# A change to a kernel

A Trainium2 kernel in Tile for eight cores. Each change is traced through the code before it is run; then its result is given, and at the end why.

## The inputs

From the reference program:

~~~python
D_MODEL = 1024
BATCH = 1
SEQ = 256
DEPTH = 2
RET_HEADS = 4
RET_QK_DIM = D_MODEL // RET_HEADS
RET_V_DIM = 2 * RET_QK_DIM
RET_QK_TOTAL = RET_HEADS * RET_QK_DIM
RET_V_TOTAL = RET_HEADS * RET_V_DIM
RET_IN_COLS = 2 * RET_QK_TOTAL + 2 * RET_V_TOTAL
RET_CHUNK = 128
ROPE_BASE = 10000.0
CONV_WIDTH = 3
D_FF = 7 * D_MODEL // 2
N_EXPERTS = 8
TOP_K = 2
NORM_EPS = 1e-6
kernel_name = "hybrid_retention_shortconv_moe"
_drawn_inputs = setup_float32
def setup_float32(seed: int = 0) -> dict:
    key = jax.random.key(0)
    ks = jax.random.split(key, 24)
    def w(k, shape, fan_in):
        return jax.random.normal(k, shape, jnp.float32) * (fan_in ** -0.5)
    def gain(k):
        return 1.0 + 0.02 * jax.random.normal(k, (D_MODEL,), jnp.float32)
    return {
        "x": jax.random.normal(ks[0], (BATCH, SEQ, D_MODEL), jnp.float32),
        "norm_mix0": gain(ks[1]),
        "ret_w_in": w(ks[2], (D_MODEL, RET_IN_COLS), D_MODEL),
        "ret_w_out": w(ks[3], (RET_V_TOTAL, D_MODEL), RET_V_TOTAL),
        "norm_ffn0": gain(ks[4]),
        "ffn_w_gate": w(ks[5], (D_MODEL, D_FF), D_MODEL),
        "ffn_w_up": w(ks[6], (D_MODEL, D_FF), D_MODEL),
        "ffn_w_down": w(ks[7], (D_FF, D_MODEL), D_FF),
        "norm_mix1": gain(ks[8]),
        "conv_w_in": w(ks[9], (D_MODEL, 3 * D_MODEL), D_MODEL),
        "conv_w": w(ks[10], (CONV_WIDTH, D_MODEL), CONV_WIDTH),
        "conv_w_out": w(ks[11], (D_MODEL, D_MODEL), D_MODEL),
        "norm_ffn1": gain(ks[12]),
        "moe_router": w(ks[13], (D_MODEL, N_EXPERTS), D_MODEL),
        "moe_w_gate": w(ks[14], (N_EXPERTS, D_MODEL, D_FF), D_MODEL),
        "moe_w_up": w(ks[15], (N_EXPERTS, D_MODEL, D_FF), D_MODEL),
        "moe_w_down": w(ks[16], (N_EXPERTS, D_FF, D_MODEL), D_FF),
        "norm_final": gain(ks[17]),
    }
def setup_float32(seed=0):
    import zlib
    import numpy as np
    out = dict(_drawn_inputs(seed))
    spreads = {}
    factors = {}
    for name, (base, spread) in spreads.items():
        noise = np.random.default_rng([zlib.crc32(name.encode()), seed]).standard_normal(out[name].shape)
        drawn = base * np.exp(spread * noise) if base else spread * noise
        out[name] = __import__('jax').numpy.asarray(drawn.astype(out[name].dtype))
    for name, factor in factors.items():
        out[name] = (out[name] * factor).astype(out[name].dtype)
    return out
def setup_inputs():
    return {k: jnp.asarray(v).astype(jnp.bfloat16) for k, v in setup_float32(0).items()}
~~~

## The kernel

This version passes the check below. Parts that the changes do not touch are left out, as marked.

~~~python
import numpy as np
import ml_dtypes
from concourse import mybir
import concourse.bass as bass
BF = mybir.dt.bfloat16
HF = mybir.dt.float16
F32 = mybir.dt.float32
I32 = mybir.dt.int32
U32 = mybir.dt.uint32
ALU = mybir.AluOpType
ACT = mybir.ActivationFunctionType
AX = mybir.AxisListType
CORES = ("core_a", "core_b", "hbm")
EPS = 1e-6
SYNC = mybir.DependencyInfo(mybir.DependencyClass.Sync, mybir.DependencyReason.DATA)
D = 1024
FF = 3584
def input_shard_spec():
    return {
        "ret_w_out": (CORES, None),
        "norm_ffn0": (CORES,),
        "ffn_w_gate": (None, CORES),
# ... lines 23 to 32 left out
def _tables():
    d = 256
    inv = 10000.0 ** (-np.arange(0, d, 2, dtype=np.float64) / d)
    ang = inv[:, None] * np.arange(256, dtype=np.float64)[None, :]
    rope = np.concatenate([np.cos(ang), np.sin(ang)], axis=1)
    lg = np.log(1.0 - 2.0 ** (-5.0 - np.arange(4, dtype=np.float64)))
    diff = np.arange(256)[None, :] - np.arange(128)[:, None]
    dec = np.where(diff[None] >= 0, np.exp(np.maximum(diff, 0)[None] * lg[:, None, None]), 0.0) / 16.0
    dec = np.repeat(dec, 2, axis=0).reshape(8 * 128, 256)
    hot = np.zeros((8, 128, 16), np.float32)
    for r in range(8):
        hot[r, :, r] = 1.0
        hot[r, :, 8] = r
    sel = np.zeros((8, 8, 128), np.float32)
    for r in range(8):
        h = r // 2
        sel[r, 2 * h:2 * h + 2] = 1.0 / 512
    bf = ml_dtypes.bfloat16
    return rope.astype(bf), dec.astype(bf), hot.reshape(8 * 128, 16), sel.reshape(64, 128).astype(bf)
def kernel(tc, ins, outs):
    nc = tc.nc
    tabs = [nc.inline_tensor(t, name=f"tab{i}") for i, t in enumerate(_tables())]
    with tc.sbuf_pool(name="persist", bufs=1) as P, tc.sbuf_pool(name="big", bufs=1) as BP:
        bufs = [
            P.tile([128, 2, 8, 128], BF, name="rX"),
            P.tile([128, 2, 8, 128], BF, name="gX"),
            P.tile([128, 8, 2, 128], BF, name="h3all"),
            P.tile([8, 256], BF, name="ssr"),
            P.tile([8, 256], F32, name="ss1"),
            P.tile([8, 256], F32, name="ss2"),
            P.tile([128, 8, 18], F32, name="lgr"),
        ]
        with tc.collective(replica_groups=[list(range(8))], shared_outs=[t[:] for t in bufs], sems=26) as cc:
            with tc.manual_schedule():
                _body(tc, ins, outs[0], cc, P, BP, bufs, tabs)
def _body(tc, ins, out, cc, P, BP, bufs, tabs):
    nc = tc.nc
    V, S, G, T, Y = nc.vector, nc.scalar, nc.gpsimd, nc.tensor, nc.sync
    x = ins["x"]
    sems = list(cc.sems)
    rX, gX, h3all, ssr, ss1, ss2, lgr = bufs
    rope_d, dec_d, hot_d, sel_d = tabs
    def quarters(t):
        v = t[:].rearrange("p a b c -> p (a b c)")
        return [v[:, q * 512:(q + 1) * 512].rearrange("p (r f) -> p r f", r=8) for q in range(4)]
    mr, fin = quarters(rX), quarters(gX)
    WGU = 16384
    E0 = 7 * WGU
    R4, R5, R6 = 4 * WGU, 5 * WGU, 6 * WGU
    place = {
        "wq": E0, "wro": E0 + 16384, "wfg": E0 + 20480, "wfd": E0 + 34816, "wci": E0 + 43008, "wco": E0 + 49152,
        "t1": R6, "t2": R6 + 2048, "gt": R6 + 4096, "sg": R6 + 6144, "qk": R6 + 8192, "diag": R6 + 10240,
        "rb0": R6 + 11264, "mask": R6 + 12288, "junk": R6 + 13312, "dec2": R6 + 15360,
        "x_sb": R5, "xT": R5 + 4096, "v": R5 + 8192, "osq": R5 + 9216, "aT": R5 + 10240, "orb": R5 + 11264,
        "rope": R5 + 12288, "dec": R5 + 13312, "sT": R5 + 13824, "orow": R5 + 14592, "xo": R5 + 15104,
        "tg": E0 + 1024, "ts": E0 + 3072, "hh": E0 + 5120, "h1g": E0, "rb1": E0 + 8192,
        "r2": E0 + 9216, "cg": E0 + 10240, "u": E0 + 11264, "yv": E0 + 12320, "yb": E0 + 13344, "yT": E0 + 14368,
        "h3s": E0 + 14880, "lgs": E0 + 15392,
        "xg": E0 + 7168, "xTo": E0 + 13344, "gfr": E0 + 47104, "hT": E0, "wd0": E0 + 16384, "wd1": E0 + 30720, "wd2": 0, "wd3": WGU, "hgf": E0 + 45056, "yt": E0 + 49152,
    }
    def sb(shape, dt, name, bufs=1, tag=None):
        if name in place:
            return BP.tile(shape, dt, name=name, offset=place[name], tag=name, bufs=bufs)
        return P.tile(shape, dt, name=name, tag=tag or name, bufs=bufs)
    def xch(dst, src, **kw):
        sem = sems.pop(0)
        inc = cc.remote_dma_broadcast_einops(dst, src, remote_sem=sem, **kw)
        cc.wait_inc(sem, inc, acquire=[dst])
    def a2a(dst, src):
        xch(dst, src, rearrange="R P S F -> S P R F")
    def ag(dst, src):
        xch(dst, src, repeat="R p f -> S p R f")
    def ag_rows(dst, src):
        xch(dst, src, repeat="R p f -> S (R p) f")
    WINDOW = 6
    queue = []
    def ld(dst, src):
        i = Y.dma_start(out=dst, in_=src)
        if len(queue) >= WINDOW:
            tc.add_manual_dep(i.ins, queue[-WINDOW].name, SYNC, reason="bounded prefetch queue")
        queue.append(i.ins)
    x_src = x[0].rearrange("(h p) d -> p h d", p=128)
    x_sb = sb([128, 2, 1024], BF, "x_sb")
    gl0 = sb([8, 128], BF, "gl0")
    gl = sb([13, 128], BF, "gl")
    for h in range(2):
        Y.dma_start(out=x_sb[:, h, :], in_=x_src[:, h, :])
    S.dma_start(out=gl0[:], in_=ins["norm_mix0"].rearrange("(k p) -> k p", p=128))
    S.dma_start(out=gl[0:8, :], in_=ins["norm_ffn1"].rearrange("(k p) -> k p", p=128))
    S.dma_start(out=gl[8:9, :], in_=ins["norm_ffn0"].rearrange("(o d) -> o d", o=1))
    S.dma_start(out=gl[9:10, :], in_=ins["norm_mix1"].rearrange("(o d) -> o d", o=1))
    S.dma_start(out=gl[10:13, :], in_=ins["conv_w"][:, :])
    pid = Y.partition_id()
    hd = pid // 2
    wq = sb([128, 8, 1024], BF, "wq")
    win = ins["ret_w_in"].rearrange("(k p) c -> p k c", p=128)
    rope = sb([128, 2, 256], BF, "rope")
    dec = sb([128, 256], BF, "dec")
    sel = sb([8, 128], BF, "sel")
    xo = sb([128, 2, 128], BF, "xo")
    wro = sb([128, 2, 1024], BF, "wro")
    wfg = sb([128, 8, 896], BF, "wfg")
    wfd = sb([112, 4, 1024], BF, "wfd")
    wci = sb([128, 8, 384], BF, "wci")
    wco = sb([128, 1024], BF, "wco")
    rtr = sb([128, 8], BF, "rtr")
    hot = sb([128, 16], F32, "hot")
    offs = [1024 + hd * 256, hd * 256, 2048 + pid * 256, 4096 + pid * 256]
    for j, o in enumerate(offs):
        for kh in range(2):
# ... lines 143 to 145 left out
        if j == 1:
            Y.dma_start(out=dec[:], in_=dec_d[bass.ds(pid * 128, 128), :])
    for e in range(2):
        Y.dma_start(out=wro[:, e, :], in_=ins["ret_w_out"][e * 128:(e + 1) * 128, :])
    Y.dma_start(out=sel[:], in_=sel_d[bass.ds(pid * 8, 8), :])
    Y.dma_start(out=xo[:], in_=x_src[:, :, bass.ds(pid * 128, 128)])
    gsrc = ins["ffn_w_gate"].rearrange("(k p) c -> p k c", p=128)
    usrc = ins["ffn_w_up"].rearrange("(k p) c -> p k c", p=128)
    for k in range(8):
        ld(wfg[:, k, 0:448], gsrc[:, k, :])
        ld(wfg[:, k, 448:896], usrc[:, k, :])
    for kk in range(4):
        for j in range(2):
            ld(wfd[:, kk, j * 512:(j + 1) * 512], ins["ffn_w_down"][kk * 112:(kk + 1) * 112, j * 512:(j + 1) * 512])
    wcs = ins["conv_w_in"].rearrange("(k p) c -> p k c", p=128)
    for j in (1, 2, 0):
        for kh in range(4):
            ld(wci[:, kh * 2:kh * 2 + 2, j * 128:(j + 1) * 128], wcs[:, kh * 2:kh * 2 + 2, bass.ds(j * 1024 + pid * 128, 128)])
    for e in range(2):
        ld(wco[:, e * 512:(e + 1) * 512], ins["conv_w_out"][:, e * 512:(e + 1) * 512])
    ld(rtr[:], ins["moe_router"][:, :])
    ld(hot[:], hot_d[bass.ds(pid * 128, 128), :])
    wgs = ins["moe_w_gate"][0].rearrange("(k p) f -> p k f", p=128)
    wus = ins["moe_w_up"][0].rearrange("(k p) f -> p k f", p=128)
    wgu = []
    def load_gu(c):
        t = BP.tile([128, 8, 2, 512], BF, name=f"wgu{c}", offset=c * WGU, tag=f"wgu{c}")
        wgu.append(t)
        for k in range(8):
            ld(t[:, k, 0, :], wgs[:, k, c * 512:(c + 1) * 512])
            ld(t[:, k, 1, :], wus[:, k, c * 512:(c + 1) * 512])
    for c in range(5):
        load_gu(c)
    ident = sb([128, 128], BF, "ident")
    identf = sb([128, 128], F32, "identf")
    ident8 = sb([128, 128], BF, "ident8")
    upper = sb([128, 128], BF, "upper")
    ones = sb([128, 128], BF, "ones")
    onesf = sb([128, 128], F32, "onesf")
# ... lines 185 to 190 left out
    G.affine_select(out=identf[:], in_=identf[:], compare_op=ALU.not_equal, fill=1.0, base=0, pattern=[[-1, 128]], channel_multiplier=1)
    V.tensor_copy(ident[:], identf[:])
    V.memset(epst[:], EPS)
    V.memset(onesf[:], 1.0)
    V.memset(ones[:], 1.0)
    V.memset(onesd[:], 1.0 / D)
    G.memset(upper[:], 0.0)
    G.affine_select(out=upper[:], in_=upper[:], compare_op=ALU.is_ge, fill=1.0, base=0, pattern=[[-1, 128]], channel_multiplier=1)
    G.iota(iota[:], pattern=[[1, 256]], base=0, channel_multiplier=0, allow_small_or_imprecise_dtypes=True)
    G.tensor_scalar(ident8[:], identf[:], 0.125, None, op0=ALU.mult)
    scr = sb([128, 1], F32, "scr")
    def rsqrt(o, i, scale=1.0):
        S.activation(o, i, ACT.Abs_reciprocal_sqrt, scale=scale, bias=epst[:])
    def preload(f):
        S.activation(scr[:], epst[:], f)
    xTo = sb([128, 256], F32, "xTo")
    xg = sb([128, 256], F32, "xg")
    h1T = sb([128, 256], F32, "h1T")
    h2T = sb([128, 256], F32, "h2T")
    h3T = sb([128, 256], F32, "h3T")
    hg = sb([128, 256], BF, "hg")
    sqT = sb([128, 256], F32, "sqT")
    ssrow = sb([1, 256], F32, "ssrow")
    rbc = sb([128, 256], F32, "rbc")
    gfin = sb([128, 1024], BF, "gfin")
    g8 = sb([128, 24], F32, "g8")
    rtg = sb([128, 8], F32, "rtg")
    with tc.psum_pool(name="pw", bufs=1) as PW:
        psa = tc.psum_pool(name="psa", bufs=7)
        PS = psa.__enter__()
        wt = PW.tile([128, 512], F32, name="wt")
        def ps():
            return PS.tile([128, 512], F32, name="ps", tag="ps")
        def psb():
            return PS.tile([128, 1024], BF, name="psb", tag="ps")
        def warm(n):
            for _ in range(n):
                T.matmul(wt[:], zer[:, 0:128], zer[:], start=True, stop=True)
# ... lines 229 to 231 left out
        ssq = sb([128, 2], F32, "ssq")
        rt = sb([128, 2], F32, "rt")
        rt2 = sb([128, 2], F32, "rt2")
        junk = sb([128, 1024], BF, "junk")
        xT = sb([128, 8, 256], BF, "xT")
        pts = [psb(), psb()]
        def xtr(h):
            for k in range(8):
                T.transpose(pts[k // 4][:, (k % 4) * 256 + h * 128:(k % 4) * 256 + h * 128 + 128], x_sb[:, h, k * 128:(k + 1) * 128], ident[:])
        xtr(0)
        S.activation(junk[:], x_sb[:, 0, :], ACT.Square, accum_out=ssq[:, 0:1])
        pg = psb()
        T.transpose(pg[:, 0:8], gl0[:], ident[0:8, 0:8])
        V.tensor_copy(g8[:, 0:8], pg[:, 0:8])
        xtr(1)
        for k in range(8):
# ... lines 248 to 250 left out
            else:
                V.tensor_scalar(xT[:, k, :], src, g8[:, k:k + 1], None, op0=ALU.mult)
        S.activation(junk[:], x_sb[:, 1, :], ACT.Square, accum_out=ssq[:, 1:2])
        rsqrt(rt[:], ssq[:], 1.0 / D)
        preload(ACT.Silu)
        diag = sb([128, 256], F32, "diag")
        G.tensor_tensor(rt2[:], rt[:], rt[:], op=ALU.mult)
        for h in range(2):
            G.tensor_scalar(diag[:, h * 128:(h + 1) * 128], identf[:], rt[:, h:h + 1], None, op0=ALU.mult)
        def proj(col, pdst, c0):
            for k in range(8):
                T.matmul(pdst[:, c0:c0 + 256], wq[:, k, col:col + 128], xT[:, k, :], start=(k == 0), stop=(k == 7))
        qk = sb([128, 2, 2, 256], BF, "qk")
        t1 = sb([128, 2, 256], F32, "t1")
        t2 = sb([128, 2, 256], F32, "t2")
        cos = rope[:, 0:1, :].to_broadcast([128, 2, 256])
        sin = rope[:, 1:2, :].to_broadcast([128, 2, 256])
        rb0 = sb([128, 256], F32, "rb0")
        mask = sb([128, 256], F32, "mask")
        dec2 = sb([128, 128], F32, "dec2")
        for w in range(2):
# ... lines 272 to 277 left out
            V.tensor_tensor(qk[:, w, 0, :], t1[:, 0, :], t2[:, 1, :], op=ALU.subtract)
            V.tensor_tensor(qk[:, w, 1, :], t1[:, 1, :], t2[:, 0, :], op=ALU.add)
        v = sb([128, 2, 256], BF, "v")
        pv_ = ps()
        for h in range(2):
            for k in range(8):
                T.matmul(pv_[:, h * 256:(h + 1) * 256], xT[:, k, h * 128:(h + 1) * 128], wq[:, k, 512:768], start=(k == 0), stop=(k == 7))
        S.copy(v[:], pv_[:].rearrange("p (a b) -> p a b", a=2))
        pr = ps()
        T.matmul(pr[:, 0:256], onesf[:], diag[:], start=True, stop=True)
        S.copy(rb0[:], pr[:, 0:256])
        G.tensor_tensor(mask[:], dec[:], rb0[:], op=ALU.mult)
        G.tensor_tensor(dec2[:], dec[:, 0:128], rb0[:, 128:256], op=ALU.mult)
        pS = ps()
        for dt in range(2):
            T.matmul(pS[:, 0:256], qk[:, 0, dt, 0:128], qk[:, 1, dt, :], start=(dt == 0), stop=(dt == 1))
        for dt in range(2):
            T.matmul(pS[:, 256:384], qk[:, 0, dt, 128:256], qk[:, 1, dt, 128:256], start=(dt == 0), stop=(dt == 1))
        sT = sb([128, 384], BF, "sT")
        V.scalar_tensor_tensor(sT[:, 0:256], pS[:, 0:256], rt2[:, 0:1], mask[:], op0=ALU.mult, op1=ALU.mult)
        V.scalar_tensor_tensor(sT[:, 256:384], pS[:, 256:384], rt2[:, 1:2], dec2[:], op0=ALU.mult, op1=ALU.mult)
        pgt = ps()
        for dt in range(2):
            proj(768 + dt * 128, pgt, dt * 256)
        gt = sb([128, 2, 256], F32, "gt")
        sg = sb([128, 2, 256], F32, "sg")
        V.tensor_tensor(gt[:], pgt[:].rearrange("p (a b) -> p a b", a=2), rb0[:].unsqueeze(1).to_broadcast([128, 2, 256]), op=ALU.mult)
        S.activation(sg[:], gt[:], ACT.Silu)
# ... lines 306 to 309 left out
        H = [slice(0, 128), slice(128, 256)]
# ... lines 311 to 327 left out
        sgo = sb([128, 2, 8, 128], BF, "sgo", tag="b4")
        orb = sb([128, 256], F32, "orb")
        def banks():
            return [ps(), ps()]
        def col(pp_, r):
            return pp_[r // 4][:, (r % 4) * 128:(r % 4 + 1) * 128]
        def v4(t):
            return t[:].rearrange("p (a b) -> p a b", a=4)
        def bc(t, h, n, parts=128):
            return t[0:parts, H[h]].unsqueeze(1).to_broadcast([parts, n, 128])
        pyo = []
# ... lines 339 to 344 left out
        ptx = psb()
# ... lines 346 to 350 left out
        S.activation(xg[:], ptx[:, 0:256], ACT.Copy, scale=g8[:, 16:17])
# ... lines 352 to 358 left out
        for c in range(5, 7):
            load_gu(c)
        warm(5)
        def psum8(h):
            p = ps()
            for r in range(8):
                T.matmul(p[:, 0:128], ident[:], rX[:, h, r, :], start=(r == 0), stop=(r == 7))
            return p
        def ssum(hT_, dst_ss, h):
            S.activation(sqT[:, H[h]], hT_[:, H[h]], ACT.Square)
            p = ps()
            T.matmul(p[0:1, 0:128], onesf[:, 0:1], sqT[:, H[h]], start=True, stop=True)
            S.copy(ssrow[:, H[h]], p[0:1, 0:128])
            ag_rows(dst_ss[:, H[h]], ssrow[:, H[h]])
        def rstd(dst, ss, h):
            p2 = ps()
            T.matmul(p2[:, 0:128], onesd[:], ss[:, H[h]], start=True, stop=True)
            rsqrt(dst[:, H[h]], p2[:, 0:128])
        def res1(h):
            p = psum8(h)
            V.scalar_tensor_tensor(hg[:, H[h]], p[:, 0:128], g8[:, 16:17], xg[:, H[h]], op0=ALU.mult, op1=ALU.add)
            ag(gX[:, h], hg[:, H[h]])
            V.tensor_tensor(h1T[:, H[h]], p[:, 0:128], xTo[:, H[h]], op=ALU.add)
        h1g = sb([128, 256], F32, "h1g")
# ... lines 383 to 386 left out
        V.tensor_scalar(h1g[:], h1T[:], g8[:, 17:18], None, op0=ALU.mult)
        warm(3)
        hh = sb([112, 2, 4, 128], HF, "hh")
        tgs = {}
        def gu(h, mm):
            pgu = ps()
            for j in range(2):
                m = mm * 2 + j
                for w in range(2):
                    c = w * 448 + m * 112
                    for k in range(8):
                        T.matmul(pgu[0:112, (j * 2 + w) * 128:(j * 2 + w + 1) * 128], wfg[:, k, c:c + 112], gX[:, h, k, :],
                                 start=(k == 0), stop=(k == 7))
            tgs[h, mm] = pgu[0:112, :].rearrange("p (j w f) -> p j w f", j=2, w=2)
        def act(h, mm):
            pv4 = tgs[h, mm]
            tg = sb([112, 2, 128], F32, "tg", bufs=2)
            ts_ = sb([112, 2, 128], F32, "ts", bufs=2)
            V.tensor_tensor(tg[:], pv4[:, :, 0, :], bc(rbc, h, 2, 112), op=ALU.mult)
            S.activation(ts_[:], tg[:], ACT.Silu)
            V.tensor_tensor(hh[:, h, mm * 2:mm * 2 + 2, :], ts_[:], pv4[:, :, 1, :], op=ALU.mult)
        sg2 = sb([128, 2, 8, 128], BF, "sg2", tag="b4")
        def evac8(dst, py):
            S.copy(dst[:, 0:4, :], v4(py[0]))
            V.tensor_copy(dst[:, 4:8, :], v4(py[1]))
        def down(h):
            py = banks()
            for r in range(8):
                for k in range(4):
                    T.matmul(col(py, r), wfd[:, k, r * 128:(r + 1) * 128], hh[:, h, k, :], start=(k == 0), stop=(k == 3))
            evac8(sg2[:, h], py)
            a2a(rX[:, h], sg2[:, h])
        def res2(h):
            p = psum8(h)
            V.tensor_tensor(h2T[:, H[h]], p[:, 0:128], rbc[:, H[h]], op=ALU.mult)
            V.scalar_tensor_tensor(hg[:, H[h]], h2T[:, H[h]], g8[:, 17:18], h1g[:, H[h]], op0=ALU.mult, op1=ALU.add)
            ag(gX[:, h], hg[:, H[h]])
            V.tensor_tensor(h2T[:, H[h]], h2T[:, H[h]], h1T[:, H[h]], op=ALU.add)
        gu(0, 0)
        rstd(rbc, ss1, 0)
        rstd(rbc, ss1, 1)
        preload(ACT.Silu)
        act(0, 0)
        gu(0, 1)
# ... lines 431 to 440 left out
        rb1 = sb([128, 256], F32, "rb1")
# ... lines 442 to 446 left out
        yT = sb([128, 256], BF, "yT")
        G.memset(u[:, 0:2], 0.0)
        sg3 = sb([128, 2, 8, 128], BF, "sg3", tag="b4")
        def conv_in(h):
            pc = ps()
            for j in (1, 2, 0):
                for k in range(8):
                    T.matmul(pc[:, j * 128:(j + 1) * 128], wci[:, k, j * 128:(j + 1) * 128], gX[:, h, k, :], start=(k == 0), stop=(k == 7))
            return pc
        def conv_mid(h, pc):
            hs = H[h]
            b0 = h * 128
            V.tensor_tensor(r2[:, hs], rb1[:, hs], rb1[:, hs], op=ALU.mult)
            V.tensor_tensor(cg[:, hs], pc[:, 128:256], r2[:, hs], op=ALU.mult)
            V.tensor_tensor(u[:, b0 + 2:b0 + 130], cg[:, hs], pc[:, 256:384], op=ALU.mult)
            V.tensor_scalar(yv[:, hs], u[:, b0 + 2:b0 + 130], g8[:, 20:21], None, op0=ALU.mult)
            V.scalar_tensor_tensor(yv[:, hs], u[:, b0 + 1:b0 + 129], g8[:, 19:20], yv[:, hs], op0=ALU.mult, op1=ALU.add)
            V.scalar_tensor_tensor(yv[:, hs], u[:, b0:b0 + 128], g8[:, 18:19], yv[:, hs], op0=ALU.mult, op1=ALU.add)
            V.tensor_tensor(yb[:, hs], pc[:, 0:128], rb1[:, hs], op=ALU.mult)
            V.tensor_tensor(yT[:, hs], yv[:, hs], yb[:, hs], op=ALU.mult)
        def conv_out(h):
            py = banks()
            for r in range(8):
                T.matmul(col(py, r), wco[:, r * 128:(r + 1) * 128], yT[:, H[h]], start=True, stop=True)
            evac8(sg3[:, h], py)
            a2a(rX[:, h], sg3[:, h])
        pcA = conv_in(0)
        rstd(rb1, ss2, 0)
# ... lines 475 to 480 left out
        rstd(rb1, ss2, 1)
# ... lines 482 to 509 left out
        psa.__exit__(None, None, None)
        psb_ = tc.psum_pool(name="psb", bufs=1, reuse_waits="tile")
        PB = psb_.__enter__()
        def ps():
            return PB.tile([128, 512], F32, name="ps", tag="ps", bufs=2)
        def psb():
            return PB.tile([128, 1024], BF, name="psb", tag="ps", bufs=2)
        dd = [PB.tile([128, 512], F32, name=f"dd{i}") for i in range(5)]
        for t in dd:
            T.matmul(t[:], zer[:, 0:128], zer[:], start=True, stop=True)
        warm(6)
        lg = sb([128, 18], F32, "lg")
# ... lines 522 to 545 left out
        pos = sb([128, 2], F32, "pos")
# ... lines 547 to 558 left out
        def dyn(ap):
            return ap.shape_from_register(sr)
# ... lines 561 to 573 left out
        wd = [sb([128, 28, 256], BF, f"wd{q}") for q in range(2)]
        hT = sb([128, 28, 256], BF, "hT")
        wds = ins["moe_w_down"][0].rearrange("(k p) d -> p k d", p=128)
        def load_wd(q):
            for k2 in range(14):
                ld(wd[q][:, k2 * 2:k2 * 2 + 2, :], wds[:, k2 * 2:k2 * 2 + 2, q * 256:(q + 1) * 256])
        gfr = sb([1, 1024], BF, "gfr")
        Y.dma_start(out=gfr[:], in_=ins["norm_final"].rearrange("(o d) -> o d", o=1))
# ... lines 582 to 626 left out
        hgf = sb([128, 2, 1024], BF, "hgf")
        sqs = sb([128, 2, 4], F32, "sqs")
        jk = sb([128, 256], BF, "jk")
        def reduce_gather(q):
            h4 = sb([128, 64], BF, "h4", bufs=2)
            with nc.allow_low_precision(reason="bf16 hidden state"):
                V.tensor_reduce(h4[:], mr[q].rearrange("p r f -> p f r"), axis=AX.X, op=ALU.add)
            ag(fin[q], h4[:])
        def post(q, eng):
            fv = fin[q].rearrange("p r (h j) -> p h r j", h=2)
            for h in range(2):
                S.activation(jk[:].rearrange("p (r j) -> p r j", r=8), fv[:, h], ACT.Square, accum_out=sqs[:, h, q:q + 1])
                eng.tensor_tensor(hgf[:, h, q * 256:(q + 1) * 256].rearrange("p (r j) -> p r j", r=8), fv[:, h],
                                  gfin[:, q * 256:(q + 1) * 256].rearrange("p (r j) -> p r j", r=8), op=ALU.mult)
        snds = {}
        def down_mm(q, ks):
            pyy = dd[3:5] if q % 2 else dd[0:2]
            for k in ks:
                for dt in range(2):
                    T.matmul(dyn(pyy[dt][:, 0:256]), wd[q][:, k, dt * 128:(dt + 1) * 128],
                             dyn(hT[:, k, :]), start=(k == 0), stop=(k == 27))
        def down_evac(q):
            pyy = dd[3:5] if q % 2 else dd[0:2]
            yt = sb([128, 2, 256], BF, "yt", bufs=2)
            S.copy(yt[:, 0, :], pyy[0][:, 0:256])
            V.tensor_copy(yt[:, 1, :], pyy[1][:, 0:256])
            return yt
        def turn(yt):
            pt = psb()
            for st in range(2):
                for dt in range(2):
                    T.transpose(pt[:, st * 256 + dt * 128:st * 256 + dt * 128 + 128], yt[:, dt, st * 128:(st + 1) * 128], ident[:])
            y = sb([128, 2, 256], BF, "y", bufs=2)
            V.tensor_copy(y[:, 0, :], pt[:, 0:256])
            S.copy(y[:, 1, :], pt[:, 256:512])
            return y
        def scatter(q, y):
            snd = sb([128, 8, 64], BF, "snd", bufs=2)
            po = ps()
            for h in range(2):
                T.matmul(po[:, h * 256:(h + 1) * 256], ident8[:], h3all[:, 2 * q:2 * q + 2, h, :], start=True, stop=False)
                for st in range(2):
                    T.matmul(po[:, h * 256:(h + 1) * 256], gs[:, st, h * 128:(h + 1) * 128], y[:, st, :], start=False, stop=(st == 1))
            sv = snd[:].rearrange("p s (h j) -> p s h j", h=2)
            for h in range(2):
                src = po[:, h * 256:(h + 1) * 256].rearrange("p (s j) -> p s j", s=8)
                if h:
                    S.copy(sv[:, :, h, :], src)
                else:
                    V.tensor_copy(sv[:, :, h, :], src)
            a2a(mr[q], snd[:])
        down_mm(0, range(28))
        yt = down_evac(0)
        for q in range(1, 4):
# ... lines 681 to 684 left out
            down_mm(q, range(20, 28))
            yt = down_evac(q)
# ... lines 687 to 690 left out
        scatter(3, turn(yt))
# ... lines 692 to 696 left out
        sf = sb([128, 2], F32, "sf")
        V.tensor_reduce(sf[:], sqs[:], axis=AX.X, op=ALU.add)
        rsqrt(sf[:], sf[:], 1.0 / D)
        V.tensor_scalar(hgf[:, 0, :], hgf[:, 0, :], sf[:, 0:1], None, op0=ALU.mult)
        Y.dma_start(out=out[0, 0:128, :], in_=hgf[:, 0, :])
        V.tensor_scalar(hgf[:, 1, :], hgf[:, 1, :], sf[:, 1:2], None, op0=ALU.mult)
        S.dma_start(out=out[0, 128:256, :], in_=hgf[:, 1, :])
        psb_.__exit__(None, None, None)
~~~

## The check

Each version is built for the chip and then run in the instruction-level simulator with its race detector on. The run must end, and the outputs must be finite and agree with the reference within bounds. A version can fail by a data race, a semaphore race, a deadlock, NaN or inf, wrong values, a read of memory that it has not written, or a refusal by the build. The simulator fills memory that was never written with NaN and refuses most reads of bytes that still belong to an earlier tile. Tile gives a tile its slot at its first write; tiles of one tag take their slots in the order in which the code first writes them, while other ready work may be reordered; a deadlock over slots is found when the kernel is built.

## Change 1, to the kernel above

~~~diff
--- before.py
+++ after.py
@@ -37,7 +37,7 @@
     rope = np.concatenate([np.cos(ang), np.sin(ang)], axis=1)
     lg = np.log(1.0 - 2.0 ** (-5.0 - np.arange(4, dtype=np.float64)))
     diff = np.arange(256)[None, :] - np.arange(128)[:, None]
-    dec = np.where(diff[None] >= 0, np.exp(np.maximum(diff, 0)[None] * lg[:, None, None]), 0.0) / 16.0
+    dec = np.where(diff[None] >= 0, np.exp(np.maximum(diff, 0)[None] * lg[:, None, None]), 0.0)
     dec = np.repeat(dec, 2, axis=0).reshape(8 * 128, 256)
     hot = np.zeros((8, 128, 16), np.float32)
     for r in range(8):
@@ -48,14 +48,14 @@
         h = r // 2
         sel[r, 2 * h:2 * h + 2] = 1.0 / 512
     bf = ml_dtypes.bfloat16
-    return rope.astype(bf), dec.astype(bf), hot.reshape(8 * 128, 16), sel.reshape(64, 128).astype(bf)
+    return rope.astype(np.float16), dec.astype(np.float16), hot.reshape(8 * 128, 16), sel.reshape(64, 128).astype(bf)
 def kernel(tc, ins, outs):
     nc = tc.nc
     tabs = [nc.inline_tensor(t, name=f"tab{i}") for i, t in enumerate(_tables())]
     with tc.sbuf_pool(name="persist", bufs=1) as P, tc.sbuf_pool(name="big", bufs=1) as BP:
         bufs = [
-            P.tile([128, 2, 8, 128], BF, name="rX"),
-            P.tile([128, 2, 8, 128], BF, name="gX"),
+            P.tile([128, 2, 8, 128], HF, name="rX"),
+            P.tile([128, 2, 8, 128], HF, name="gX"),
             P.tile([128, 8, 2, 128], BF, name="h3all"),
             P.tile([8, 256], BF, name="ssr"),
             P.tile([8, 256], F32, name="ss1"),
@@ -73,7 +73,7 @@
     rX, gX, h3all, ssr, ss1, ss2, lgr = bufs
     rope_d, dec_d, hot_d, sel_d = tabs
     def quarters(t):
-        v = t[:].rearrange("p a b c -> p (a b c)")
+        v = t[:].rearrange("p a b c -> p (a b c)").bitcast(BF)
         return [v[:, q * 512:(q + 1) * 512].rearrange("p (r f) -> p r f", r=8) for q in range(4)]
     mr, fin = quarters(rX), quarters(gX)
     WGU = 16384
@@ -81,14 +81,14 @@
     R4, R5, R6 = 4 * WGU, 5 * WGU, 6 * WGU
     place = {
         "wq": E0, "wro": E0 + 16384, "wfg": E0 + 20480, "wfd": E0 + 34816, "wci": E0 + 43008, "wco": E0 + 49152,
-        "t1": R6, "t2": R6 + 2048, "gt": R6 + 4096, "sg": R6 + 6144, "qk": R6 + 8192, "diag": R6 + 10240,
-        "rb0": R6 + 11264, "mask": R6 + 12288, "junk": R6 + 13312, "dec2": R6 + 15360,
+        "t1": R6, "t2": R6 + 2048, "xn": R4, "sg": R6 + 6144, "qk": R6 + 8192, "diag": R6 + 10240,
+        "junk": R6 + 13312,
         "x_sb": R5, "xT": R5 + 4096, "v": R5 + 8192, "osq": R5 + 9216, "aT": R5 + 10240, "orb": R5 + 11264,
         "rope": R5 + 12288, "dec": R5 + 13312, "sT": R5 + 13824, "orow": R5 + 14592, "xo": R5 + 15104,
-        "tg": E0 + 1024, "ts": E0 + 3072, "hh": E0 + 5120, "h1g": E0, "rb1": E0 + 8192,
+        "tg": E0 + 1024, "ts": E0 + 3072, "hh": E0 + 5120, "rg1": E0, "inv1": E0 + 7168, "rb1": E0 + 8192,
         "r2": E0 + 9216, "cg": E0 + 10240, "u": E0 + 11264, "yv": E0 + 12320, "yb": E0 + 13344, "yT": E0 + 14368,
         "h3s": E0 + 14880, "lgs": E0 + 15392,
-        "xg": E0 + 7168, "xTo": E0 + 13344, "gfr": E0 + 47104, "hT": E0, "wd0": E0 + 16384, "wd1": E0 + 30720, "wd2": 0, "wd3": WGU, "hgf": E0 + 45056, "yt": E0 + 49152,
+        "xTo": E0 + 13344, "rg0": R6 + 4096, "inv0": R6 + 5120, "f1": R6 + 12288, "rtmp": E0 + 15488, "gfr": E0 + 47104, "hT": E0, "wd0": E0 + 16384, "wd1": E0 + 30720, "wd2": 0, "wd3": WGU, "hgf": E0 + 45056, "yt": E0 + 49152,
     }
     def sb(shape, dt, name, bufs=1, tag=None):
         if name in place:
@@ -104,12 +104,11 @@
         xch(dst, src, repeat="R p f -> S p R f")
     def ag_rows(dst, src):
         xch(dst, src, repeat="R p f -> S (R p) f")
-    WINDOW = 6
     queue = []
-    def ld(dst, src):
+    def ld(dst, src, w=6):
         i = Y.dma_start(out=dst, in_=src)
-        if len(queue) >= WINDOW:
-            tc.add_manual_dep(i.ins, queue[-WINDOW].name, SYNC, reason="bounded prefetch queue")
+        if len(queue) >= w:
+            tc.add_manual_dep(i.ins, queue[-w].name, SYNC, reason="bounded prefetch queue")
         queue.append(i.ins)
     x_src = x[0].rearrange("(h p) d -> p h d", p=128)
     x_sb = sb([128, 2, 1024], BF, "x_sb")
@@ -122,15 +121,16 @@
     S.dma_start(out=gl[8:9, :], in_=ins["norm_ffn0"].rearrange("(o d) -> o d", o=1))
     S.dma_start(out=gl[9:10, :], in_=ins["norm_mix1"].rearrange("(o d) -> o d", o=1))
     S.dma_start(out=gl[10:13, :], in_=ins["conv_w"][:, :])
+    wro = sb([128, 2, 1024], BF, "wro")
+    Y.dma_start(out=wro[:, 0, :], in_=ins["ret_w_out"][0:128, :])
     pid = Y.partition_id()
     hd = pid // 2
     wq = sb([128, 8, 1024], BF, "wq")
     win = ins["ret_w_in"].rearrange("(k p) c -> p k c", p=128)
-    rope = sb([128, 2, 256], BF, "rope")
-    dec = sb([128, 256], BF, "dec")
+    rope = sb([128, 2, 256], HF, "rope")
+    dec = sb([128, 256], HF, "dec")
     sel = sb([8, 128], BF, "sel")
     xo = sb([128, 2, 128], BF, "xo")
-    wro = sb([128, 2, 1024], BF, "wro")
     wfg = sb([128, 8, 896], BF, "wfg")
     wfd = sb([112, 4, 1024], BF, "wfd")
     wci = sb([128, 8, 384], BF, "wci")
@@ -145,24 +145,22 @@
             Y.dma_start(out=rope[:], in_=rope_d[:, :].rearrange("p (a b) -> p a b", a=2))
         if j == 1:
             Y.dma_start(out=dec[:], in_=dec_d[bass.ds(pid * 128, 128), :])
-    for e in range(2):
-        Y.dma_start(out=wro[:, e, :], in_=ins["ret_w_out"][e * 128:(e + 1) * 128, :])
+    Y.dma_start(out=wro[:, 1, :], in_=ins["ret_w_out"][128:256, :])
     Y.dma_start(out=sel[:], in_=sel_d[bass.ds(pid * 8, 8), :])
     Y.dma_start(out=xo[:], in_=x_src[:, :, bass.ds(pid * 128, 128)])
     gsrc = ins["ffn_w_gate"].rearrange("(k p) c -> p k c", p=128)
     usrc = ins["ffn_w_up"].rearrange("(k p) c -> p k c", p=128)
-    for k in range(8):
-        ld(wfg[:, k, 0:448], gsrc[:, k, :])
-        ld(wfg[:, k, 448:896], usrc[:, k, :])
+    for k in range(0, 8, 2):
+        ld(wfg[:, k:k + 2, 0:448], gsrc[:, k:k + 2, :], 4)
+        ld(wfg[:, k:k + 2, 448:896], usrc[:, k:k + 2, :], 4)
     for kk in range(4):
-        for j in range(2):
-            ld(wfd[:, kk, j * 512:(j + 1) * 512], ins["ffn_w_down"][kk * 112:(kk + 1) * 112, j * 512:(j + 1) * 512])
+        ld(wfd[:, kk, :], ins["ffn_w_down"][kk * 112:(kk + 1) * 112, :], 4)
     wcs = ins["conv_w_in"].rearrange("(k p) c -> p k c", p=128)
     for j in (1, 2, 0):
-        for kh in range(4):
-            ld(wci[:, kh * 2:kh * 2 + 2, j * 128:(j + 1) * 128], wcs[:, kh * 2:kh * 2 + 2, bass.ds(j * 1024 + pid * 128, 128)])
+        for kh in range(2):
+            ld(wci[:, kh * 4:kh * 4 + 4, j * 128:(j + 1) * 128], wcs[:, kh * 4:kh * 4 + 4, bass.ds(j * 1024 + pid * 128, 128)], 4)
     for e in range(2):
-        ld(wco[:, e * 512:(e + 1) * 512], ins["conv_w_out"][:, e * 512:(e + 1) * 512])
+        ld(wco[:, e * 512:(e + 1) * 512], ins["conv_w_out"][:, e * 512:(e + 1) * 512], 4)
     ld(rtr[:], ins["moe_router"][:, :])
     ld(hot[:], hot_d[bass.ds(pid * 128, 128), :])
     wgs = ins["moe_w_gate"][0].rearrange("(k p) f -> p k f", p=128)
@@ -178,6 +176,7 @@
         load_gu(c)
     ident = sb([128, 128], BF, "ident")
     identf = sb([128, 128], F32, "identf")
+    identh = sb([128, 128], HF, "identh")
     ident8 = sb([128, 128], BF, "ident8")
     upper = sb([128, 128], BF, "upper")
     ones = sb([128, 128], BF, "ones")
@@ -190,6 +189,7 @@
     G.memset(identf[:], 0.0)
     G.affine_select(out=identf[:], in_=identf[:], compare_op=ALU.not_equal, fill=1.0, base=0, pattern=[[-1, 128]], channel_multiplier=1)
     V.tensor_copy(ident[:], identf[:])
+    V.tensor_copy(identh[:], identf[:])
     V.memset(epst[:], EPS)
     V.memset(onesf[:], 1.0)
     V.memset(ones[:], 1.0)
@@ -204,11 +204,10 @@
     def preload(f):
         S.activation(scr[:], epst[:], f)
     xTo = sb([128, 256], F32, "xTo")
-    xg = sb([128, 256], F32, "xg")
     h1T = sb([128, 256], F32, "h1T")
     h2T = sb([128, 256], F32, "h2T")
     h3T = sb([128, 256], F32, "h3T")
-    hg = sb([128, 256], BF, "hg")
+    hg = sb([128, 256], HF, "hg")
     sqT = sb([128, 256], F32, "sqT")
     ssrow = sb([1, 256], F32, "ssrow")
     rbc = sb([128, 256], F32, "rbc")
@@ -231,43 +230,45 @@
             T.matmul(t[:], zer[:, 0:128], zer[:], start=True, stop=True)
         ssq = sb([128, 2], F32, "ssq")
         rt = sb([128, 2], F32, "rt")
-        rt2 = sb([128, 2], F32, "rt2")
+        inv = sb([128, 2], F32, "inv")
         junk = sb([128, 1024], BF, "junk")
-        xT = sb([128, 8, 256], BF, "xT")
-        pts = [psb(), psb()]
-        def xtr(h):
+        xn = sb([128, 2, 1024], HF, "xn")
+        xT = sb([128, 8, 256], HF, "xT")
+        def psh():
+            return PS.tile([128, 1024], HF, name="psh", tag="ps")
+        preload(ACT.Abs_reciprocal_sqrt)
+        pts = [psh(), psh()]
+        for h in range(2):
+            S.activation(junk[:], x_sb[:, h, :], ACT.Square, accum_out=ssq[:, h:h + 1])
+            rsqrt(rt[:, h:h + 1], ssq[:, h:h + 1], 1.0 / D)
+            V.tensor_scalar(xn[:, h, :], x_sb[:, h, :], rt[:, h:h + 1], None, op0=ALU.mult)
             for k in range(8):
-                T.transpose(pts[k // 4][:, (k % 4) * 256 + h * 128:(k % 4) * 256 + h * 128 + 128], x_sb[:, h, k * 128:(k + 1) * 128], ident[:])
-        xtr(0)
-        S.activation(junk[:], x_sb[:, 0, :], ACT.Square, accum_out=ssq[:, 0:1])
-        pg = psb()
-        T.transpose(pg[:, 0:8], gl0[:], ident[0:8, 0:8])
-        V.tensor_copy(g8[:, 0:8], pg[:, 0:8])
-        xtr(1)
+                T.transpose(pts[k // 4][:, (k % 4) * 256 + h * 128:(k % 4) * 256 + h * 128 + 128], xn[:, h, k * 128:(k + 1) * 128], identh[:])
+            if h == 0:
+                pg = psb()
+                T.transpose(pg[:, 0:8], gl0[:], ident[0:8, 0:8])
+                V.tensor_copy(g8[:, 0:8], pg[:, 0:8])
+        preload(ACT.Silu)
         for k in range(8):
             src = pts[k // 4][:, (k % 4) * 256:(k % 4 + 1) * 256]
             if k % 2:
                 S.activation(xT[:, k, :], src, ACT.Copy, scale=g8[:, k:k + 1])
             else:
                 V.tensor_scalar(xT[:, k, :], src, g8[:, k:k + 1], None, op0=ALU.mult)
-        S.activation(junk[:], x_sb[:, 1, :], ACT.Square, accum_out=ssq[:, 1:2])
-        rsqrt(rt[:], ssq[:], 1.0 / D)
-        preload(ACT.Silu)
-        diag = sb([128, 256], F32, "diag")
-        G.tensor_tensor(rt2[:], rt[:], rt[:], op=ALU.mult)
-        for h in range(2):
-            G.tensor_scalar(diag[:, h * 128:(h + 1) * 128], identf[:], rt[:, h:h + 1], None, op0=ALU.mult)
+        diag = sb([128, 2, 256], F32, "diag")
+        G.tensor_scalar(inv[:], ssq[:], 1.0 / D, EPS, op0=ALU.mult, op1=ALU.add)
+        G.tensor_tensor(inv[:], inv[:], rt[:], op=ALU.mult)
+        for h in range(2):
+            G.tensor_scalar(diag[:, 0, h * 128:(h + 1) * 128], identf[:], rt[:, h:h + 1], None, op0=ALU.mult)
+            G.tensor_scalar(diag[:, 1, h * 128:(h + 1) * 128], identf[:], inv[:, h:h + 1], None, op0=ALU.mult)
         def proj(col, pdst, c0):
             for k in range(8):
                 T.matmul(pdst[:, c0:c0 + 256], wq[:, k, col:col + 128], xT[:, k, :], start=(k == 0), stop=(k == 7))
-        qk = sb([128, 2, 2, 256], BF, "qk")
+        qk = sb([128, 2, 2, 256], HF, "qk")
         t1 = sb([128, 2, 256], F32, "t1")
         t2 = sb([128, 2, 256], F32, "t2")
         cos = rope[:, 0:1, :].to_broadcast([128, 2, 256])
         sin = rope[:, 1:2, :].to_broadcast([128, 2, 256])
-        rb0 = sb([128, 256], F32, "rb0")
-        mask = sb([128, 256], F32, "mask")
-        dec2 = sb([128, 128], F32, "dec2")
         for w in range(2):
             pq = ps()
             for dt in range(2):
@@ -277,32 +278,25 @@
             V.tensor_tensor(t2[:], pv, sin, op=ALU.mult)
             V.tensor_tensor(qk[:, w, 0, :], t1[:, 0, :], t2[:, 1, :], op=ALU.subtract)
             V.tensor_tensor(qk[:, w, 1, :], t1[:, 1, :], t2[:, 0, :], op=ALU.add)
-        v = sb([128, 2, 256], BF, "v")
+        v = sb([128, 2, 256], HF, "v")
         pv_ = ps()
         for h in range(2):
             for k in range(8):
                 T.matmul(pv_[:, h * 256:(h + 1) * 256], xT[:, k, h * 128:(h + 1) * 128], wq[:, k, 512:768], start=(k == 0), stop=(k == 7))
         S.copy(v[:], pv_[:].rearrange("p (a b) -> p a b", a=2))
-        pr = ps()
-        T.matmul(pr[:, 0:256], onesf[:], diag[:], start=True, stop=True)
-        S.copy(rb0[:], pr[:, 0:256])
-        G.tensor_tensor(mask[:], dec[:], rb0[:], op=ALU.mult)
-        G.tensor_tensor(dec2[:], dec[:, 0:128], rb0[:, 128:256], op=ALU.mult)
         pS = ps()
         for dt in range(2):
             T.matmul(pS[:, 0:256], qk[:, 0, dt, 0:128], qk[:, 1, dt, :], start=(dt == 0), stop=(dt == 1))
         for dt in range(2):
             T.matmul(pS[:, 256:384], qk[:, 0, dt, 128:256], qk[:, 1, dt, 128:256], start=(dt == 0), stop=(dt == 1))
-        sT = sb([128, 384], BF, "sT")
-        V.scalar_tensor_tensor(sT[:, 0:256], pS[:, 0:256], rt2[:, 0:1], mask[:], op0=ALU.mult, op1=ALU.mult)
-        V.scalar_tensor_tensor(sT[:, 256:384], pS[:, 256:384], rt2[:, 1:2], dec2[:], op0=ALU.mult, op1=ALU.mult)
+        sT = sb([128, 384], HF, "sT")
+        V.scalar_tensor_tensor(sT[:, 0:256], pS[:, 0:256], 1.0 / 16, dec[:], op0=ALU.mult, op1=ALU.mult)
+        V.scalar_tensor_tensor(sT[:, 256:384], pS[:, 256:384], 1.0 / 16, dec[:, 0:128], op0=ALU.mult, op1=ALU.mult)
         pgt = ps()
         for dt in range(2):
             proj(768 + dt * 128, pgt, dt * 256)
-        gt = sb([128, 2, 256], F32, "gt")
         sg = sb([128, 2, 256], F32, "sg")
-        V.tensor_tensor(gt[:], pgt[:].rearrange("p (a b) -> p a b", a=2), rb0[:].unsqueeze(1).to_broadcast([128, 2, 256]), op=ALU.mult)
-        S.activation(sg[:], gt[:], ACT.Silu)
+        S.activation(sg[:], pgt[:].rearrange("p (a b) -> p a b", a=2), ACT.Silu)
         osq = sb([128, 2, 256], BF, "osq")
         aT = sb([128, 2, 256], HF, "aT")
         orow = sb([1, 256], BF, "orow")
@@ -325,7 +319,7 @@
             T.matmul(pss[0:1, 0:256], ones[:, 0:1], osq[:, e, :], start=(e == 0), stop=(e == 1))
         V.tensor_copy(orow[:], pss[0:1, 0:256])
         ag_rows(ssr[:], orow[:])
-        sgo = sb([128, 2, 8, 128], BF, "sgo", tag="b4")
+        sgo = sb([128, 2, 8, 128], HF, "sgo", tag="b4")
         orb = sb([128, 256], F32, "orb")
         def banks():
             return [ps(), ps()]
@@ -348,7 +342,12 @@
         T.transpose(ptx[:, 256:269], gl[:], ident[0:13, 0:13])
         V.tensor_copy(g8[:, 8:21], ptx[:, 256:269])
         S.copy(xTo[:], ptx[:, 0:256])
-        S.activation(xg[:], ptx[:, 0:256], ACT.Copy, scale=g8[:, 16:17])
+        pr = ps()
+        T.matmul(pr[:], onesf[:], diag[:].rearrange("p a b -> p (a b)"), start=True, stop=True)
+        rg0 = sb([128, 256], F32, "rg0")
+        inv0 = sb([128, 256], F32, "inv0")
+        S.activation(rg0[:], pr[:, 0:256], ACT.Copy, scale=g8[:, 16:17])
+        S.copy(inv0[:], pr[:, 256:512])
         prb = ps()
         T.matmul(prb[:, 0:256], sel[:], ssr[:], start=True, stop=True)
         rsqrt(orb[:], prb[:, 0:256])
@@ -362,7 +361,7 @@
         def psum8(h):
             p = ps()
             for r in range(8):
-                T.matmul(p[:, 0:128], ident[:], rX[:, h, r, :], start=(r == 0), stop=(r == 7))
+                T.matmul(p[:, 0:128], identh[:], rX[:, h, r, :], start=(r == 0), stop=(r == 7))
             return p
         def ssum(hT_, dst_ss, h):
             S.activation(sqT[:, H[h]], hT_[:, H[h]], ACT.Square)
@@ -370,21 +369,25 @@
             T.matmul(p[0:1, 0:128], onesf[:, 0:1], sqT[:, H[h]], start=True, stop=True)
             S.copy(ssrow[:, H[h]], p[0:1, 0:128])
             ag_rows(dst_ss[:, H[h]], ssrow[:, H[h]])
-        def rstd(dst, ss, h):
+        def rstd(ss, h, scale, prev, r=None):
             p2 = ps()
             T.matmul(p2[:, 0:128], onesd[:], ss[:, H[h]], start=True, stop=True)
-            rsqrt(dst[:, H[h]], p2[:, 0:128])
+            rr = r if r is not None else sb([128, 256], F32, "rtmp")
+            rsqrt(rr[:, H[h]], p2[:, 0:128])
+            V.tensor_tensor(scale[:, H[h]], rr[:, H[h]], prev[:, H[h]], op=ALU.mult)
+            return p2
         def res1(h):
             p = psum8(h)
-            V.scalar_tensor_tensor(hg[:, H[h]], p[:, 0:128], g8[:, 16:17], xg[:, H[h]], op0=ALU.mult, op1=ALU.add)
+            V.tensor_tensor(h1T[:, H[h]], p[:, 0:128], xTo[:, H[h]], op=ALU.add)
+            V.tensor_tensor(hg[:, H[h]], h1T[:, H[h]], rg0[:, H[h]], op=ALU.mult)
             ag(gX[:, h], hg[:, H[h]])
-            V.tensor_tensor(h1T[:, H[h]], p[:, 0:128], xTo[:, H[h]], op=ALU.add)
-        h1g = sb([128, 256], F32, "h1g")
+        rg1 = sb([128, 256], F32, "rg1")
+        inv1 = sb([128, 256], F32, "inv1")
+        f1 = sb([128, 256], F32, "f1")
         res1(0)
         res1(1)
         ssum(h1T, ss1, 0)
         ssum(h1T, ss1, 1)
-        V.tensor_scalar(h1g[:], h1T[:], g8[:, 17:18], None, op0=ALU.mult)
         warm(3)
         hh = sb([112, 2, 4, 128], HF, "hh")
         tgs = {}
@@ -400,12 +403,12 @@
             tgs[h, mm] = pgu[0:112, :].rearrange("p (j w f) -> p j w f", j=2, w=2)
         def act(h, mm):
             pv4 = tgs[h, mm]
-            tg = sb([112, 2, 128], F32, "tg", bufs=2)
+            tg = sb([112, 2, 2, 128], F32, "tg")
             ts_ = sb([112, 2, 128], F32, "ts", bufs=2)
-            V.tensor_tensor(tg[:], pv4[:, :, 0, :], bc(rbc, h, 2, 112), op=ALU.mult)
-            S.activation(ts_[:], tg[:], ACT.Silu)
-            V.tensor_tensor(hh[:, h, mm * 2:mm * 2 + 2, :], ts_[:], pv4[:, :, 1, :], op=ALU.mult)
-        sg2 = sb([128, 2, 8, 128], BF, "sg2", tag="b4")
+            V.tensor_tensor(tg[:].rearrange("p j w f -> p (j w) f"), pv4.rearrange("p j w f -> p (j w) f"), bc(f1, h, 4, 112), op=ALU.mult)
+            S.activation(ts_[:], tg[:, :, 0, :], ACT.Silu)
+            V.tensor_tensor(hh[:, h, mm * 2:mm * 2 + 2, :], ts_[:], tg[:, :, 1, :], op=ALU.mult)
+        sg2 = sb([128, 2, 8, 128], HF, "sg2", tag="b4")
         def evac8(dst, py):
             S.copy(dst[:, 0:4, :], v4(py[0]))
             V.tensor_copy(dst[:, 4:8, :], v4(py[1]))
@@ -418,15 +421,16 @@
             a2a(rX[:, h], sg2[:, h])
         def res2(h):
             p = psum8(h)
-            V.tensor_tensor(h2T[:, H[h]], p[:, 0:128], rbc[:, H[h]], op=ALU.mult)
-            V.scalar_tensor_tensor(hg[:, H[h]], h2T[:, H[h]], g8[:, 17:18], h1g[:, H[h]], op0=ALU.mult, op1=ALU.add)
+            V.tensor_tensor(h2T[:, H[h]], p[:, 0:128], h1T[:, H[h]], op=ALU.add)
+            V.tensor_tensor(hg[:, H[h]], h2T[:, H[h]], rg1[:, H[h]], op=ALU.mult)
             ag(gX[:, h], hg[:, H[h]])
-            V.tensor_tensor(h2T[:, H[h]], h2T[:, H[h]], h1T[:, H[h]], op=ALU.add)
         gu(0, 0)
-        rstd(rbc, ss1, 0)
-        rstd(rbc, ss1, 1)
+        p2s = [rstd(ss1, h, f1, inv0, rbc) for h in range(2)]
         preload(ACT.Silu)
         act(0, 0)
+        for h in range(2):
+            V.scalar_tensor_tensor(inv1[:, H[h]], p2s[h][:, 0:128], EPS, rbc[:, H[h]], op0=ALU.add, op1=ALU.mult)
+        V.tensor_scalar(rg1[:], rbc[:], g8[:, 17:18], None, op0=ALU.mult)
         gu(0, 1)
         act(0, 1)
         gu(1, 0)
@@ -444,9 +448,9 @@
         u = sb([128, 258], F32, "u")
         yv = sb([128, 256], F32, "yv")
         yb = sb([128, 256], F32, "yb")
-        yT = sb([128, 256], BF, "yT")
+        yT = sb([128, 256], HF, "yT")
         G.memset(u[:, 0:2], 0.0)
-        sg3 = sb([128, 2, 8, 128], BF, "sg3", tag="b4")
+        sg3 = sb([128, 2, 8, 128], HF, "sg3", tag="b4")
         def conv_in(h):
             pc = ps()
             for j in (1, 2, 0):
@@ -471,14 +475,14 @@
             evac8(sg3[:, h], py)
             a2a(rX[:, h], sg3[:, h])
         pcA = conv_in(0)
-        rstd(rb1, ss2, 0)
+        rstd(ss2, 0, rb1, inv1)
         conv_mid(0, pcA)
         res2(1)
         conv_out(0)
         ssum(h2T, ss2, 1)
         warm(4)
         pcB = conv_in(1)
-        rstd(rb1, ss2, 1)
+        rstd(ss2, 1, rb1, inv1)
         conv_mid(1, pcB)
         warm(4)
         conv_out(1)
@@ -517,7 +521,6 @@
         dd = [PB.tile([128, 512], F32, name=f"dd{i}") for i in range(5)]
         for t in dd:
             T.matmul(t[:], zer[:, 0:128], zer[:], start=True, stop=True)
-        warm(6)
         lg = sb([128, 18], F32, "lg")
         V.tensor_reduce(lg[:], lgr[:].rearrange("p r c -> p c r"), axis=AX.X, op=ALU.add)
         lgv = lg[:].rearrange("p (h c) -> p h c", h=2)
@@ -543,6 +546,7 @@
         T.matmul(pp[:, 4:5], ones[:], mkb[:, 1:2], start=False, stop=True, skip_group_check=True)
         T.matmul(pp[:, 0:2], upper[:], mkb[:], start=True, stop=False, skip_group_check=True)
         T.matmul(pp[:, 1:2], ones[:], mkb[:, 0:1], start=False, stop=True, skip_group_check=True)
+        warm(2)
         pos = sb([128, 2], F32, "pos")
         cnt = sb([128, 1], I32, "cnt")
         mrs = sb([128, 2], F32, "mrs")
@@ -571,6 +575,7 @@
                     S.activation(xs[:, k, :], px[:, j * 256:(j + 1) * 256], ACT.Copy, scale=g8[:, 8 + k:9 + k])
                 else:
                     V.tensor_scalar(xs[:, k, :], px[:, j * 256:(j + 1) * 256], g8[:, 8 + k:9 + k], None, op0=ALU.mult)
+        warm(4)
         wd = [sb([128, 28, 256], BF, f"wd{q}") for q in range(2)]
         hT = sb([128, 28, 256], BF, "hT")
         wds = ins["moe_w_down"][0].rearrange("(k p) d -> p k d", p=128)
@@ -682,12 +687,12 @@
             y = turn(yt)
             down_mm(q, range(10, 20))
             scatter(q - 1, y)
-            down_mm(q, range(20, 28))
-            yt = down_evac(q)
             if q >= 2:
                 reduce_gather(q - 2)
             if q >= 3:
                 post(q - 3, V)
+            down_mm(q, range(20, 28))
+            yt = down_evac(q)
         scatter(3, turn(yt))
         reduce_gather(2)
         post(1, V)
@@ -697,8 +702,9 @@
         sf = sb([128, 2], F32, "sf")
         V.tensor_reduce(sf[:], sqs[:], axis=AX.X, op=ALU.add)
         rsqrt(sf[:], sf[:], 1.0 / D)
-        V.tensor_scalar(hgf[:, 0, :], hgf[:, 0, :], sf[:, 0:1], None, op0=ALU.mult)
-        Y.dma_start(out=out[0, 0:128, :], in_=hgf[:, 0, :])
-        V.tensor_scalar(hgf[:, 1, :], hgf[:, 1, :], sf[:, 1:2], None, op0=ALU.mult)
-        S.dma_start(out=out[0, 128:256, :], in_=hgf[:, 1, :])
+        for h in range(2):
+            for j in range(2):
+                js = slice(j * 512, (j + 1) * 512)
+                V.tensor_scalar(hgf[:, h, js], hgf[:, h, js], sf[:, h:h + 1], None, op0=ALU.mult)
+                (Y if j == 0 else S).dma_start(out=out[0, h * 128:(h + 1) * 128, js], in_=hgf[:, h, js])
         psb_.__exit__(None, None, None)
~~~

### Trace

1. The diff in order.
- `_tables`: `/ 16.0` dropped; `rope` and `dec` become fp16.
- `rX`, `gX` become HF; `quarters` gains `.bitcast(BF)`.
- `place`: drops `gt`, `rb0`, `mask`, `dec2`, `h1g`, `xg`; adds `xn` at R4, `rg0`, `inv0`, `f1` in R6, `rg1`, `inv1`, `rtmp` in E0.
- `ld` takes `w`; loads are regrouped and half of `wro` moves earlier.
- `identh`, `xn`, `psh`, `inv` and a doubled `diag` appear; x is normalised before the transposes.
- Retention loses `rb0`/`mask`/`dec2`/`rt2`; `pr` moves after `ptx` and makes `rg0`, `inv0`.
- `psum8` uses `identh`; `rstd`, `res1`, `act`, `res2` are rewritten.
- `warm` calls move; `reduce_gather`/`post` move before the last `down_mm` part; the output leaves in four pieces.

2. Norm algebra, first layer. `xn = x*rt`, then `xT` is scaled by `g8`. Previously `rt2` (key rows, for k and v) and `rb0` (query columns) applied the factors; now q, k, v and gate carry them. `1.0 / 16` on `pS` replaces the table's `/ 16.0`. The gate is now `Silu` of `pgt` directly. These agree.

3. Norm algebra, FFN. `inv = (ssq/D + EPS)*rt`, which is 1/rt. `pr` sums the diagonal over partitions, so columns 0:256 hold rt and 256:512 hold 1/rt. `hg = h1T*rg0` is h1·rt·g. `f1 = rbc*inv0` gives rstd1/rt, so `tg` is correct for both gate and up. `hh` then needs no later factor, and `res2` adds `h1T` directly. The removed `* rbc` in `res2` is therefore replaced.

4. Norm algebra, conv. `inv1 = (p2 + EPS)*rbc = 1/rbc`; `rg1 = rbc*g8[:,17]`; `rb1 = rtmp*inv1`. This is the second norm over `h2T*rbc*g`, as required. `p2s` is read after `act(0, 0)`; at that point the PSUM tag holds pgu and two p2 tiles, 3 of 7 slots.

5. Dtypes. `wq` BF with `xT` HF mixes two 2-byte types; the printed kernel already multiplies `wfd` BF by `hh` HF. The `xn` transpose has HF in, `identh` HF and `psh` HF out, matching the TensorE rule that a transpose writes the input dtype. `psum8` has HF on both sides. All-to-all pairs: `rX` HF with `sgo`, `sg2`, `sg3` HF; through `ag`, `gX` with `hg` HF. The late quarters are BF views with `snd` and `h4` BF, 2 bytes each, so shapes do not change.

6. Engine legality. `inv`, `diag` on GpSimd read only SBUF. The new VectorE instructions of `act`, `res1`, `res2` and `inv1` have at most one PSUM tensor each: `pv4`, `p` or `p2s[h]`. The Trainium skill's PSUM page allows one. `pr` writes 512 fp32, exactly one bank.

7. E0 layout in bytes. `rg1` 0–1024, `tg` 2·2·128·4 = 2048 at 1024–3072, `ts` two of 1024 to 5120, `hh` to 7168, `inv1` to 8192, `rb1` from 8192. No overlap. `rtmp` 15488–16512 runs 128 bytes into `wro` at 16384. Is `wro` still live? It feeds only the retention output projection, long finished; `wd0` at 16384 comes later than the last `rtmp` read. Closed by slot release.

8. R6 layout. `diag` 10240–12288, `f1` 12288–13312, `junk` 13312–15360; `rg0` 4096–5120, `inv0` 5120–6144, `sg` 6144–8192. Disjoint among themselves. But `load_gu(6)` fills all of R6 and stands in the code before `f1` is first written. Does wgu6 take the bytes first? `rg0` and `inv0` are written before that load, and `inv0` is last read by `V.tensor_tensor(scale[:, H[h]], rr[:, H[h]], prev[:, H[h]], op=ALU.mult)` at h=1. The first write of `f1` is the same line at h=0. So wgu6 cannot have its slot until `inv0` is released, and `f1` is already placed by then. wgu6 then also waits for `act(1, 1)`, which needs nothing from wgu6. The blocked loads sit on the sync queue; the next work there is for MoE. No cycle, since tags differ and ready work may pass the blocked load.

9. R4: `xn` (4096 bytes) lies inside wgu4, and `for c in range(5): load_gu(c)` stands earlier in the code than the first `xn` write. Nothing holds R4 beforehand. If wgu4 were placed first, `xn` would wait for wgu4's MoE readers, which depend on `xn`: a deadlock at the build. When is wgu4 ready? Its first load has 22 named loads (8+4+6+2+2) and 4·16 = 64 wgu loads ahead, each but the first four tied by `queue[-w]` with a Sync dependency. At a window of 6 that is about eleven rounds after the weight loads, each with the roughly 2 µs fixed DMA cost the Trainium skill gives on its DMA page. The first `xn` write needs one x load, one Square and one rsqrt.

10. Thus, where slots are given as first writes become ready, `xn` is placed far ahead of wgu4, and wgu4 waits for the `xn` transposes, which depend on no wgu4 bytes. The tags differ, so the one-tag order does not force wgu4 first. Whether the manual schedule follows code order strictly is not visible; this is the open risk.

11. Loads. `ld(..., 4)` followed by the default 6 indexes `queue[-6]` only when six entries exist. Bytes covered: `wfg` in k pairs 0–7, `wfd` whole rows, `wci` kh 0–1 of four each, both halves of `wro`. All are complete.

12. Scale of fp16: x normalised, `hg` near unit rms and `dec` at most 1 all stay well within range. Overflow has no visible source, and precision improves over bf16.

13. PSUM order near `pr`: `pyo` may hold banks while `ptx`, `pr`, `prb` are taken. The `pyo` lines are left out. `pr` is read only by ScalarE copies, which need no `pyo`, so its slot is released without waiting for the last read of `pyo`.

14. Moved `reduce_gather`. For q=2 it follows `scatter(1, y)` and waits for `mr[0]`, sent in `scatter(0, ...)` during q=1 on every core. The order of `sems.pop(0)` calls is the same as before, because `down_mm` and `down_evac` take none. VectorE then reaches `down_evac` later, but no sender waits for that to deliver `mr[0]`. `post(0, V)` at q=3 needs `fin[0]` from q=2. No cycle.

15. Output: four slices of `hgf`, each scaled then sent, cover both h and both halves of 512 columns, without overlap. `Silu` after `preload` keeps the right result whichever table is loaded.

16. Weighing. No wrong factor, unwritten read or illegal operand stands. The riskiest new access is the `xn` write at R4 against wgu4; it is closed by `tc.add_manual_dep(i.ins, queue[-w].name, SYNC, ...)` holding wgu4's first write back. If slots were nevertheless given in strict code order, a build deadlock would come first. The forecast is a pass, with deadlock as the main alternative.

Verdict before the run: it passes the check (chance of passing: 63 in 100).

### Result

The version deadlocked.

~~~text
concourse.bass_interp.DeadlockException: Deadlock detected!
Tile xn_322 (needed by I-329, InstTensorScalarPtr from kernel.py::244) is waiting for a slot of tag 'xn' (without tag= or offset=, a tile's tag is its name) of pool 'big' (bufs=1); live tiles on the bytes of that tag's free slots: wgu4_240.
If tiles on the same bytes must be live at the same time, give one of them other bytes, for example with offset= or a larger ring window.
Core 0, ins I-330, InstMatmult from kernel.py::246 deadlocked waiting for instruction I-329, InstTensorScalarPtr from kernel.py::244 to complete in instruction I-330
Core 0, ins I-331, InstMatmult from kernel.py::246 deadlocked waiting for instruction I-329, InstTensorScalarPtr from kernel.py::244 to complete in instruction I-331
Core 0, ins I-331, InstMatmult from kernel.py::246 deadlocked waiting for instruction I-330, InstMatmult from kernel.py::246 to start in instruction I-331
Core 0, ins I-332, InstMatmult from kernel.py::246 deadlocked waiting for instruction I-331, InstMatmult from kernel.py::246 to start in instruction I-332
Core 0, ins I-333, InstMatmult from kernel.py::246 deadlocked waiting for instruction I-332, InstMatmult from /
~~~

## Trying a fix

Step 9 names this fault; step 10 dismisses it. `xn_322` at R4 meets `wgu4_240`. Tile orders first writes on overlapping bytes by program order, and `load_gu(4)` comes first. The same slip hits `f1`, placed in R6 but first written after `load_gu(6)`. `rg0` and `inv0` also outlive that load.

~~~diff
--- before.py
+++ after.py
@@ -82,5 +82,5 @@
     place = {
         "wq": E0, "wro": E0 + 16384, "wfg": E0 + 20480, "wfd": E0 + 34816, "wci": E0 + 43008, "wco": E0 + 49152,
-        "t1": R6, "t2": R6 + 2048, "xn": R4, "sg": R6 + 6144, "qk": R6 + 8192, "diag": R6 + 10240,
+        "t1": R6, "t2": R6 + 2048, "xn": R6, "sg": R6 + 6144, "qk": R6 + 8192, "diag": R6 + 10240,
         "junk": R6 + 13312,
         "x_sb": R5, "xT": R5 + 4096, "v": R5 + 8192, "osq": R5 + 9216, "aT": R5 + 10240, "orb": R5 + 11264,
@@ -89,5 +89,5 @@
         "r2": E0 + 9216, "cg": E0 + 10240, "u": E0 + 11264, "yv": E0 + 12320, "yb": E0 + 13344, "yT": E0 + 14368,
         "h3s": E0 + 14880, "lgs": E0 + 15392,
-        "xTo": E0 + 13344, "rg0": R6 + 4096, "inv0": R6 + 5120, "f1": R6 + 12288, "rtmp": E0 + 15488, "gfr": E0 + 47104, "hT": E0, "wd0": E0 + 16384, "wd1": E0 + 30720, "wd2": 0, "wd3": WGU, "hgf": E0 + 45056, "yt": E0 + 49152,
+        "xTo": E0 + 13344, "rg0": E0 + 10240, "inv0": E0 + 11264, "f1": E0 + 9216, "rtmp": E0 + 15488, "gfr": E0 + 47104, "hT": E0, "wd0": E0 + 16384, "wd1": E0 + 30720, "wd2": 0, "wd3": WGU, "hgf": E0 + 45056, "yt": E0 + 49152,
     }
     def sb(shape, dt, name, bufs=1, tag=None):
~~~

The 4096 bytes of `xn` end at R6 + 4096, exactly those of `t1` and `t2`, whose first writes follow its transposes. `f1`, `rg0` and `inv0` reuse dead `wq` bytes and later yield to `r2`, `cg` and `u`. No pool grows. The new risk is a left-out early write or late read on those bytes; a hidden slot fault in PSUM or a numerical miss weighs more. Chance of passing: 85 in 100.

The patched version passed the check.

The run confirms that `xn` fits at R6 and that the patched version passes. It was not run on a chip. The patch cures the fault and keeps the whole change. No run tests the move of `f1`, `rg0` or `inv0` alone. It adds a wait: `G.memset(u[:, 0:2], 0.0)` now waits for the last read of `inv0`. Issuing `load_gu(4)` after the transposes would also mend `xn`.

## Why change 1 failed

Of placed tiles that overlap, Tile keeps the first writes in program order, and each waits for the last use of the tiles written earlier on its bytes. The check's statement gives the slot at the first write; the program order between overlapping offsets is Tile's rule. Here `xn` waits for the last MoE read of wgu4, and the MoE work depends on `xn`, so neither can come first. Before the change no early tile lay in `R4`. The early tiles of `R5` and `R6` were written ahead of `for c in range(5, 7):`, and `xg` and `h1g`, written or read after it, lay in E0.

On a chip. The build stops while the instructions are being ordered, so no program exists and nothing reaches a chip.

The trace in hindsight. Step 9 had the pair and the consequence, then steps 10 and 16 dismissed it. "`xn` is placed far ahead of wgu4" assumed that slots on shared bytes follow estimated DMA time. The edge `tc.add_manual_dep(i.ins, queue[-w].name, SYNC, ...)` ties a load to earlier loads, and none of them ties wgu4 to `xn`. The counts of 22 and 64 earlier loads are right but decide nothing.

Step 8 slips in the same way. A live `inv0` does keep wgu6 waiting, but that does not let `f1` go first: `load_gu(6)` stands earlier in the code, so `f1` has to wait for wgu6. The last read of `inv0` stands behind the first write of `f1` on VectorE, so by the rule this is a second cycle. The first deadlock stopped the build before it could show, and the patched version moves both tiles, so no run shows it.

To carry over. When a tile is given an offset inside bytes that a prefetch also uses, compare where the code first writes each. A temporary that the prefetch's readers depend on has to be written before the prefetch in the code, or lie on other bytes; neither a queue window nor another live tile supplies that order.
